# A change to a kernel

A Trainium2 kernel in Tile for eight cores. Each change is traced through the code before it is run; then its result is given, and at the end why.

## The inputs

From the reference program:

~~~python
D_MODEL = 1024
BATCH = 1
SEQ = 2048
DEPTH = 1
D_MIX = 2 * D_MODEL
GROUP_W = D_MIX // 4
HEAD_DIM = 64
N_HEADS_DIFF = GROUP_W // (2 * HEAD_DIM)
DIFF_V_DIM = 2 * HEAD_DIM
N_HEADS_SB = GROUP_W // HEAD_DIM
N_HEADS_FOX = GROUP_W // HEAD_DIM
N_HEADS_MEM = 4
MEM_HEAD_DIM = GROUP_W // N_HEADS_MEM
MEM_LEN = 256
NUM_BUCKETS = 32
MAX_DISTANCE = 128
BLOCK_Q = 128
EPS = 1e-6
NEG = -1e30
COL_SIZES = (GROUP_W, GROUP_W, GROUP_W, GROUP_W, GROUP_W, GROUP_W, GROUP_W, GROUP_W, GROUP_W, N_HEADS_FOX, GROUP_W, D_MIX)
D_IN_PROJ = sum(COL_SIZES)
COL_SPLITS = tuple(int(c) for c in np.cumsum(COL_SIZES)[:-1])
kernel_name = 'hybrid_diff_stickbreak_fox_mem_block'
_drawn_inputs = setup_float32
def setup_float32(seed: int = 0) -> dict:
    key = jax.random.key(0)
    ks = jax.random.split(key, 12)
    f32 = jnp.float32
    x = jax.random.normal(ks[0], (BATCH, SEQ, D_MODEL), f32)
    mem = jax.random.normal(ks[1], (BATCH, MEM_LEN, D_MODEL), f32)
    w_in = jax.random.normal(ks[2], (DEPTH, D_MODEL, D_IN_PROJ), f32) * D_MODEL ** -0.5
    b_forget = jax.random.uniform(ks[3], (DEPTH, N_HEADS_FOX), f32, minval=1.0, maxval=4.0)
    w_mem_kv = jax.random.normal(ks[4], (DEPTH, D_MODEL, 2 * GROUP_W), f32) * D_MODEL ** -0.5
    w_out = jax.random.normal(ks[5], (DEPTH, D_MIX, D_MODEL), f32) * D_MIX ** -0.5
    pre_norm = 1.0 + 0.05 * jax.random.normal(ks[6], (DEPTH, D_MODEL), f32)
    post_norm = 1.0 + 0.05 * jax.random.normal(ks[7], (DEPTH, D_MODEL), f32)
    mem_norm = 1.0 + 0.05 * jax.random.normal(ks[8], (DEPTH, D_MODEL), f32)
    diff_lambda = 0.1 * jax.random.normal(ks[9], (DEPTH, 4, HEAD_DIM), f32)
    diff_head_norm = 1.0 + 0.05 * jax.random.normal(ks[10], (DEPTH, DIFF_V_DIM), f32)
    rel_bias = 0.5 * jax.random.normal(ks[11], (NUM_BUCKETS, N_HEADS_DIFF), f32)
    return {'x': x, 'mem': mem, 'w_in': w_in, 'b_forget': b_forget, 'w_mem_kv': w_mem_kv,
            'w_out': w_out, 'pre_norm': pre_norm, 'post_norm': post_norm, 'mem_norm': mem_norm,
            'diff_lambda': diff_lambda, 'diff_head_norm': diff_head_norm, 'rel_bias': rel_bias}
def setup_float32(seed=0):
    import zlib
    import numpy as np
    out = dict(_drawn_inputs(seed))
    spreads = {}
    factors = {'mem_norm': 8.0, 'diff_lambda': 4.915, 'b_forget': 2.778, 'diff_head_norm': 8.0}
    for name, (base, spread) in spreads.items():
        noise = np.random.default_rng([zlib.crc32(name.encode()), seed]).standard_normal(out[name].shape)
        drawn = base * np.exp(spread * noise) if base else spread * noise
        out[name] = __import__('jax').numpy.asarray(drawn.astype(out[name].dtype))
    for name, factor in factors.items():
        out[name] = (out[name] * factor).astype(out[name].dtype)
    return out
def setup_inputs():
    return {k: jnp.asarray(v).astype(jnp.bfloat16) for k, v in setup_float32(0).items()}
~~~

## The kernel

This version passes the check below. Parts that the changes do not touch are left out, as marked.

~~~python
import math
import ml_dtypes
import numpy as np
import concourse.bass as bass
import concourse.tile as tile
from concourse import mybir
BF = mybir.dt.bfloat16
F32 = mybir.dt.float32
AF = mybir.ActivationFunctionType
OP = mybir.AluOpType
AX = mybir.AxisListType
ET = mybir.EngineType
GROUP = [list(range(8))]
NCH = 4
EPS = 1e-6
def input_shard_spec():
    return {"rel_bias": (None, ("core_a", "core_b"))}
def _bucket_table():
    n = np.arange(256)
    nf = np.maximum(n, 1).astype(np.float32)
    large = 16 + (np.log(nf / np.float32(16)) / np.float32(math.log(8.0)) * np.float32(16)).astype(np.int32)
    large = np.minimum(large, 31)
    bk = np.where(n < 16, n, large)
    oh = np.zeros((32, 384), np.float32)
    for d in range(256):
        oh[bk[d], d + 127] += 1.0
        oh[31, d + 127] -= 1.0
    return oh
def _consts():
    l = np.arange(128)[:, None]
    j = np.arange(128)[None, :]
    ident = (l == j).astype(np.float32)
    tri8 = np.where(l >= j, -8.0, 0.0).astype(np.float32)
    one8 = np.full((128, 128), -8.0, np.float32)
    strict = (j > l).astype(np.float32)
# ... lines 36 to 42 stand in the diff
    from contextlib import ExitStack
    with ExitStack() as st:
        _body(tc, nc, ins, outs, st)
def _body(tc, nc, ins, outs, st):
    x = ins["x"][0]
    mem = ins["mem"][0]
    w_in = ins["w_in"][0].rearrange("(k p) n -> p k n", p=128)
    w_kv = ins["w_mem_kv"][0].rearrange("(k p) n -> p k n", p=128)
    w_out = ins["w_out"][0]
    out = outs[0][0]
    pid = nc.partition_id()
    head = pid // 2
    par = pid % 2
    pool = st.enter_context(tc.sbuf_pool(name="const", bufs=1))
    work = st.enter_context(tc.sbuf_pool(name="work", bufs=1))
    gp = st.enter_context(tc.psum_pool(name="gp", bufs=3))
# ... lines 59 to 163 stand in the diff
    fB = [pool.tile([128, 512], BF, name=f"fB{c}") for c in range(NCH)]
    E = pool.tile([128, 256], BF, name="E")
    tz = nc.dram_tensor("tzscratch", [1, 384], BF)
# ... lines 167 to 190 stand in the diff
            ls = work.tile([128, 2], F32, name="ls")
            nc.vector.tensor_reduce(ls[:], l32[:], axis=AX.X, op=OP.add)
            le = work.tile([128, 2], F32, name="le")
            nc.scalar.activation(le[:], ls[:], AF.Exp)
# ... lines 195 to 223 stand in the diff
                nc.tensor.matmul(ps[:], w[:, k, :], hT[c][:, k, :], start=(k == 0), stop=(k == 7))
            nc.vector.tensor_copy(dst[:], ps[:])
        def proj_f(c):
            proj_qk(c, wf, fA[c])
            nc.sync.dma_start(out=fB[c][0:64, :], in_=fA[c][64:128, :])
            nc.sync.dma_start(out=fB[c][64:128, :], in_=fA[c][0:64, :])
        def proj_v(c, t):
            b = 4 * c + t
# ... lines 232 to 245 stand in the diff
            nc.vector.scalar_tensor_tensor(ab[:], xf[:, s], -1.0, xf[:, s], op0=OP.mult, op1=OP.min)
            lf = work.tile([128, 4], F32, name="lf")
            nc.scalar.activation(ab[:], ab[:], AF.Exp)
            nc.scalar.activation(ab[:], ab[:], AF.Ln, bias=1.0)
            nc.vector.tensor_scalar(lf[:], xf[:, s], 0.0, None, op0=OP.min)
            nc.vector.tensor_tensor(lf[:], lf[:], ab[:], op=OP.subtract)
            ps = gp.tile([128, 512], F32, name="g")
            nc.tensor.matmul(ps[:, 0:4], cumu, lf[:], start=True, stop=True)
            nc.tensor.matmul(ps[:, 4:8], ones32, lf[:], start=True, stop=True)
# ... lines 255 to 323 stand in the diff
            a = Cell()
            a.c = c
            a.S = work.tile([128, 512], BF, name="Ssum", bufs=2)
            nc.gpsimd.memset(a.S[:], 0.0)
            a.bias = work.tile([128, 16], F32, name="fbias", bufs=2)
            nb = 4 * c + 4
            nc.vector.tensor_scalar(a.bias[:, 0:nb], ccol[:, 0:nb], base[:, 4 * c + 2:4 * c + 3], -1.0, op0=OP.subtract, op1=OP.mult)
            a.accA = ap_.tile([128, 3, 129], F32, name="accA")
            a.accB = ap_.tile([128, 389], F32, name="accB")
# ... lines 333 to 335 left out
        def scores(a, b):
# ... lines 337 to 342 left out
            psD = gp.tile([128, 512], F32, name="g")
            psS = sp_.tile([128, 512], F32, name="s")
            psF = gp.tile([128, 512], F32, name="g")
            sl = slice(off, 512)
            nc.tensor.matmul(psD[:, sl], kA[kc][0:64, ko:ko + 128], qA[c][0:64, sl], start=True, stop=True)
            nc.tensor.matmul(psS[:, sl], kA[kc][64:128, ko:ko + 128], qA[c][64:128, sl], start=True, stop=True)
# ... lines 349 to 353 left out
            e1 = work.tile([128, 512], F32, name="e1", bufs=2)
            nc.scalar.activation(e1[:, sl], psS[:, sl], AF.Exp, scale=0.125)
            u.sp = work.tile([128, 512], BF, name="sp", bufs=3)
# ... lines 357 to 361 left out
            if i >= -1:
                es = 0 if i >= 0 else 128
                n = min(256 - es, 512 - off)
                nc.vector.tensor_tensor(u.pD[:, off:off + n], u.pD[:, off:off + n], E[:, es:es + n], op=OP.mult)
            u.pF = work.tile([128, 512], BF, name="pF", bufs=3)
            nc.scalar.activation(u.pF[:, sl], psF[:, sl], AF.Exp, bias=a.bias[:, b:b + 1], scale=0.125)
            if i >= 0:
                nc.vector.tensor_tensor(u.pF[:, off:off + 128], u.pF[:, off:off + 128], causal, op=OP.mult)
            return u
        def tri(u):
            a, sl = u.a, slice(u.off, 512)
            nc.tensor.matmul(u.psS[:, sl], tri8, u.sp[:, sl], start=False, stop=True, skip_group_check=True)
            lo = u.off + (128 if u.i >= 0 else 0)
            if lo < 512:
                nc.tensor.matmul(u.psS[:, lo:512], one8, a.S[:, lo:512], start=False, stop=True, skip_group_check=True)
            if u.b > 0:
                nc.vector.tensor_tensor(a.S[:, sl], a.S[:, sl], u.sp[:, sl], op=OP.add)
            u.pS = work.tile([128, 512], BF, name="pS", bufs=3)
            nc.scalar.activation(u.pS[:, sl], u.psS[:, sl], AF.Exp, scale=0.125)
            if u.i >= 0:
                nc.vector.tensor_tensor(u.pS[:, u.off:u.off + 128], u.pS[:, u.off:u.off + 128], strict, op=OP.mult)
        def acc_of(a, t):
            d = a.accA[:, t, :] if t < 3 else a.accB[:, 0:129]
            f = a.accB[:, 129 + 65 * t:194 + 65 * t]
            return d, f, a.accC[:, t, :]
        def pv(u):
            a, b = u.a, u.b
            for t in range(u.off // 128, 4):
                d, f, s = acc_of(a, t)
                ts = slice(t * 128, (t + 1) * 128)
                for key, o, p, v in ((("A" if t < 3 else "B"), d, u.pD, V[:, b, 0:129]),
                                     ("B", f, u.pF, V[:, b, 193:258]),
                                     ("C", s, u.pS, V[:, b, 129:193])):
                    nc.tensor.matmul(o, p[:, ts], v, start=(key not in a.started), stop=(b == 0), skip_group_check=True)
# ... lines 396 to 489 stand in the diff
            cells = list(range(4 * c + 3, -1, -1))
            us = []
            def step(i):
                if i == 0:
                    box["a"] = attn_begin(c)
                a = box["a"]
                if i < len(cells):
                    us.append(scores(a, cells[i]))
                if 0 <= i - 1 < len(cells):
                    tri(us[i - 1])
                if 0 <= i - 2 < len(cells):
                    pv(us[i - 2])
                if i == len(cells) + 1:
                    attn_end(a)
            return [lambda i=i: step(i) for i in range(len(cells) + 2)]
        def merge(a, b):
            na, nb = len(a), len(b)
            i = j = 0
            while i < na or j < nb:
                if j >= nb or (i < na and (i + 0.5) * nb <= (j + 0.5) * na):
                    a[i]()
                    i += 1
# ... lines 512 to 525 stand in the diff
~~~

## The check

Each version is built for the chip and then run in the instruction-level simulator with its race detector on. The run must end, and the outputs must be finite and agree with the reference within bounds. A version can fail by a data race, a semaphore race, a deadlock, NaN or inf, wrong values, a read of memory that it has not written, or a refusal by the build. The simulator fills memory that was never written with NaN and refuses most reads of bytes that still belong to an earlier tile. Tile gives a tile its slot at its first write; tiles of one tag take their slots in the order in which the code first writes them, while other ready work may be reordered; a deadlock over slots is found when the kernel is built. The race detector takes semaphore waits and drains, with what follows from them, as order. Queue order serves between TensorE's matmuls and transposes, except in the row-tile case below; on another engine it does not order a compute instruction's write after an earlier compute instruction's read, whatever the distance. It also counts as data races, when nothing orders them, two engines on one PSUM bank and 32-partition quadrant, reads included; two matmuls from different row tiles of one tiling mode into one bank and quadrant; and two Pool instructions in which different Q7 cores both read or both write the same 16 partitions, the cores being counted from each operand's start partition. A wait on an engine's compute instruction covers its earlier compute instructions. Most reads of SBUF or PSUM bytes last written under another tensor's name are refused, padding included.

## Change 1, to the kernel above

~~~diff
--- before.py
+++ after.py
@@ -36,7 +36,8 @@
     causal = (j >= l).astype(np.float32)
     cumu = (l <= j).astype(np.float32)
     ones = np.ones((128, 128), np.float32)
-    return (np.concatenate([ident, tri8, one8, strict, causal, ident[::-1]], axis=1).astype(ml_dtypes.bfloat16),
+    pairm = (l % 64 == j % 64).astype(np.float32)
+    return (np.concatenate([ident, tri8, one8, strict, causal, ident[::-1], pairm], axis=1).astype(ml_dtypes.bfloat16),
             np.concatenate([cumu, ones], axis=1))
 def kernel(tc, ins, outs):
     nc = tc.nc
@@ -59,105 +60,103 @@
     sp_ = st.enter_context(tc.psum_pool(name="spp", bufs=2))
     ap_ = st.enter_context(tc.psum_pool(name="app", bufs=1))
     nc.scalar.preload_act_table_set("natural_log_exp_and_others")
-    xt = [None] * NCH
-    for c in range(NCH):
-        xt[c] = pool.tile([128, 4, 1024], BF, name=f"xt{c}", tag="xt", bufs=2)
-    for t in range(4):
-        nc.sync.dma_start(out=xt[0][:, t, :], in_=x[t * 128:(t + 1) * 128, :])
+    xr = [pool.tile([128, 1024], BF, name=f"xr{j}") for j in range(2)]
+    for j in range(2):
+        for u in range(2):
+            nc.sync.dma_start(out=xr[j][u * 64:(u + 1) * 64, :], in_=x[bass.ds(pid * 64 + (2 * j + u) * 512, 64), :])
     cb_np, cst_np = _consts()
     cb_d = nc.inline_tensor(cb_np, name="cstb")
     cst_d = nc.inline_tensor(cst_np, name="cst")
     oh_d = nc.inline_tensor(_bucket_table(), name="ohb")
-    cb = pool.tile([128, 768], BF, name="cb")
+    cb = pool.tile([128, 896], BF, name="cb")
     nc.scalar.dma_start(out=cb[:], in_=cb_d[:, :])
+    gb = pool.tile([128, 16], BF, name="gb")
+    with nc.allow_non_contiguous_dma(reason="norm weights by partition"):
+        nc.scalar.dma_start(out=gb[:, 0:8], in_=ins["pre_norm"][0].rearrange("(k p) -> p k", p=128))
+        nc.scalar.dma_start(out=gb[:, 8:16], in_=ins["mem_norm"][0].rearrange("(k p) -> p k", p=128))
+    relb = pool.tile([32, 1], BF, name="relb")
+    nc.scalar.dma_start(out=relb[:], in_=ins["rel_bias"][:, :])
+    oh = pool.tile([32, 384], F32, name="oh")
+    nc.scalar.dma_start(out=oh[:], in_=oh_d[:, :])
     cst = pool.tile([128, 256], F32, name="cst")
-    nc.scalar.dma_start(out=cst[:], in_=cst_d[:, :])
     ident = cb[:, 0:128]
     tri8 = cb[:, 128:256]
     one8 = cb[:, 256:384]
     strict = cb[:, 384:512]
     causal = cb[:, 512:640]
     flip = cb[:, 640:768]
+    pair = cb[:, 768:896]
     cumu = cst[:, 0:128]
     ones32 = cst[:, 128:256]
-    gb = pool.tile([128, 8], BF, name="gb")
-    nc.scalar.dma_start(out=gb[:], in_=ins["pre_norm"][0].rearrange("(k p) -> p k", p=128))
-    g32 = pool.tile([128, 8], F32, name="g32")
-    nc.vector.tensor_copy(g32[:], gb[:])
+    g32 = pool.tile([128, 16], F32, name="g32")
     wk = pool.tile([128, 8, 128], BF, name="wk")
     wq = pool.tile([128, 8, 128], BF, name="wq")
     wf = pool.tile([128, 8, 128], BF, name="wf")
     wv = pool.tile([128, 8, 449], BF, name="wv")
     wm = pool.tile([128, 8, 256], BF, name="wm")
+    wkv = pool.tile([128, 8, 256], BF, name="wkv")
+    memx = pool.tile([32, 1024], BF, name="memx")
     c64 = lambda base: w_in[:, :, bass.ds(pid * 64 + base, 64)]
     c128 = lambda base: w_in[:, :, bass.ds(head * 128 + base, 128)]
-    g = nc.gpsimd
-    g.dma_start(out=wk[:, :, 0:64], in_=c64(512))
-    g.dma_start(out=wk[:, :, 64:128], in_=c64(2048))
-    g.dma_start(out=wq[:, :, 0:64], in_=c64(0))
-    g.dma_start(out=wq[:, :, 64:128], in_=c64(1536))
-    g.dma_start(out=wf[:, :, 0:64], in_=c64(3072))
-    g.dma_start(out=wf[:, :, 64:128], in_=c64(3584))
-    g.dma_start(out=wv[:, :, 0:128], in_=c128(1024))
-    g.dma_start(out=wv[:, :, 128:192], in_=c64(2560))
-    g.dma_start(out=wv[:, :, 192:256], in_=c64(4096))
-    g.dma_start(out=wv[:, :, 256:320], in_=c64(5128))
-    g.dma_start(out=wv[:, :, 320:384], in_=c64(5128 + 512))
-    g.dma_start(out=wv[:, :, 384:448], in_=c64(5128 + 1024))
+    ld = nc.sync.dma_start
+    ld(out=wk[:, :, 0:64], in_=c64(512))
+    ld(out=wk[:, :, 64:128], in_=c64(2048))
+    ld(out=wq[:, :, 0:64], in_=c64(0))
+    ld(out=wq[:, :, 64:128], in_=c64(1536))
+    ld(out=wf[:, :, 0:64], in_=c64(3072))
+    ld(out=wf[:, :, 64:128], in_=c64(3584))
+    ld(out=wv[:, :, 0:128], in_=c128(1024))
+    ld(out=wv[:, :, 128:192], in_=c64(2560))
+    ld(out=wv[:, :, 192:256], in_=c64(4096))
     with nc.allow_non_contiguous_dma(reason="one logit column"):
-        g.dma_start(out=wv[:, :, 448:449], in_=w_in[:, :, bass.ds(pid + 4608, 1)])
-    g.dma_start(out=wm[:, :, 0:128], in_=c128(4616))
-    g.dma_start(out=wm[:, :, 128:256], in_=c128(5128 + 1536))
-    relb = pool.tile([32, 1], BF, name="relb")
-    nc.scalar.dma_start(out=relb[:], in_=ins["rel_bias"][:, :])
-    oh = pool.tile([32, 384], F32, name="oh")
-    nc.scalar.dma_start(out=oh[:], in_=oh_d[:, :])
-    for c in range(1, NCH):
-        nc.sync.dma_start(out=xt[c][:], in_=x[c * 512:(c + 1) * 512, :].rearrange("(n p) m -> p n m", p=128))
-    memx = pool.tile([128, 2, 1024], BF, name="memx")
-    nc.sync.dma_start(out=memx[:], in_=mem.rearrange("(n p) m -> p n m", p=128))
-    mg = pool.tile([128, 8], BF, name="mg")
-    nc.sync.dma_start(out=mg[:], in_=ins["mem_norm"][0].rearrange("(k p) -> p k", p=128))
-    wkv = pool.tile([128, 8, 256], BF, name="wkv")
-    nc.sync.dma_start(out=wkv[:, :, 0:128], in_=w_kv[:, :, bass.ds(head * 128, 128)])
-    nc.sync.dma_start(out=wkv[:, :, 128:256], in_=w_kv[:, :, bass.ds(head * 128 + 512, 128)])
+        ld(out=wv[:, :, 256:257], in_=w_in[:, :, bass.ds(pid + 4608, 1)])
+    ld(out=wv[:, :, 257:321], in_=c64(5128))
+    ld(out=wv[:, :, 321:385], in_=c64(5128 + 512))
+    ld(out=wv[:, :, 385:449], in_=c64(5128 + 1024))
     bfb = pool.tile([128, 1], BF, name="bfb")
-    nc.sync.dma_start(out=bfb[:], in_=ins["b_forget"][0:1, bass.ds(pid, 1)].partition_broadcast(128))
+    ld(out=bfb[:], in_=ins["b_forget"][0:1, bass.ds(pid, 1)].partition_broadcast(128))
+    ld(out=cst[:], in_=cst_d[:, :])
+    ld(out=memx[:], in_=mem[bass.ds(pid * 32, 32), :])
+    ld(out=wkv[:, :, 0:128], in_=w_kv[:, :, bass.ds(head * 128, 128)])
+    ld(out=wkv[:, :, 128:256], in_=w_kv[:, :, bass.ds(head * 128 + 512, 128)])
+    ld(out=wm[:, :, 0:128], in_=c128(4616))
+    ld(out=wm[:, :, 128:256], in_=c128(5128 + 1536))
     dlb = pool.tile([128, 256], BF, name="dlb")
-    nc.sync.dma_start(out=dlb[:], in_=ins["diff_lambda"].rearrange("o a d -> o (a d)").partition_broadcast(128))
-    dhn = pool.tile([128, 128], BF, name="dhn")
-    nc.sync.dma_start(out=dhn[:], in_=ins["diff_head_norm"][0:1, :].partition_broadcast(128))
-    pnb = pool.tile([128, 1024], BF, name="pnb")
-    nc.sync.dma_start(out=pnb[:], in_=ins["post_norm"][0:1, :].partition_broadcast(128))
+    ld(out=dlb[:], in_=ins["diff_lambda"].rearrange("o a d -> o (a d)").partition_broadcast(128))
+    dhn = pool.tile([128, 1], BF, name="dhn")
+    with nc.allow_non_contiguous_dma(reason="norm weights by partition"):
+        ld(out=dhn[:], in_=ins["diff_head_norm"][0].rearrange("(p o) -> p o", o=1))
+    pnb = pool.tile([128, 512], BF, name="pnb")
+    for u in range(2):
+        ld(out=pnb[u * 64:(u + 1) * 64, :], in_=ins["post_norm"][0:1, u * 512:(u + 1) * 512].partition_broadcast(64))
     wo = pool.tile([128, 16, 1024], BF, name="wo")
-    nc.sync.dma_start(out=wo[:, 0:4, :], in_=w_out[0:512, :].rearrange("(k p) n -> p k n", p=128))
-    nc.sync.dma_start(out=wo[0:64, 4:12, :], in_=w_out[512:1024, :].rearrange("(k p) n -> p k n", p=64))
-    nc.sync.dma_start(out=wo[64:128, 4:12, :], in_=w_out[1024:1536, :].rearrange("(k p) n -> p k n", p=64))
-    nc.sync.dma_start(out=wo[:, 12:16, :], in_=w_out[1536:2048, :].rearrange("(k p) n -> p k n", p=128))
-    def fold(w, n, gv):
-        nc.vector.tensor_tensor(w[:], w[:], gv[:].unsqueeze(2).to_broadcast([128, 8, n]), op=OP.mult)
-    fold(wk, 128, g32)
-    fold(wq, 128, g32)
-    fold(wf, 128, g32)
-    fold(wv, 449, g32)
-    fold(wm, 256, g32)
+    ld(out=wo[:, 0:4, :], in_=w_out[0:512, :].rearrange("(k p) n -> p k n", p=128))
+    ld(out=wo[0:64, 4:12, :], in_=w_out[512:1024, :].rearrange("(k p) n -> p k n", p=64))
+    ld(out=wo[64:128, 4:12, :], in_=w_out[1024:1536, :].rearrange("(k p) n -> p k n", p=64))
+    ld(out=wo[:, 12:16, :], in_=w_out[1536:2048, :].rearrange("(k p) n -> p k n", p=128))
+    xo = [pool.tile([128, 512], BF, name=f"xo{c}") for c in range(NCH)]
+    for c in range(NCH):
+        for u in range(2):
+            ld(out=xo[c][u * 64:(u + 1) * 64, :], in_=x[bass.ds(pid * 64 + c * 512, 64), u * 512:(u + 1) * 512])
     bf32 = pool.tile([128, 1], F32, name="bf32")
-    nc.vector.tensor_copy(bf32[:], bfb[:])
     base = pool.tile([128, 17], F32, name="base")
     nc.vector.memset(base[:, 0:1], 0.0)
     zer = pool.tile([128, 16], F32, name="zer")
     nc.vector.memset(zer[:], 0.0)
+    epsc = pool.tile([128, 1], F32, name="epsc")
+    nc.vector.memset(epsc[:], EPS)
     xf = pool.tile([128, 16], F32, name="xf")
     ccol = pool.tile([128, 16], F32, name="ccol")
-    V = pool.tile([128, 16, 258], BF, name="V")
+    V = pool.tile([128, 16, 450], BF, name="V")
     nc.gpsimd.memset(V[:, :, 0:1], 1.0)
-    nc.gpsimd.memset(V[:, :, 257:258], 1.0)
-    G = pool.tile([128, 16, 128], BF, name="G")
-    send = [pool.tile([128, 8, 384], BF, name=f"send{s}") for s in range(2)]
-    recv = [pool.tile([128, 8, 384], BF, name=f"recv{s}") for s in range(2)]
-    mine = [pool.tile([128, 1024], BF, name=f"mine{s}") for s in range(2)]
-    hT = [pool.tile([128, 8, 512], BF, name=f"hT{c}", tag="hT", bufs=2) for c in range(NCH)]
-    hH = pool.tile([128, 8, 256], BF, name="hH")
+    G = pool.tile([128, 16, 256], BF, name="G")
+    send = [pool.tile([128, 8, 224], BF, name=f"send{s}") for s in range(NCH)]
+    recv = [pool.tile([128, 8, 224], BF, name=f"recv{s}") for s in range(NCH)]
+    mine = [pool.tile([128, 512], BF, name=f"mine{s}") for s in range(NCH)]
+    hTs = [pool.tile([128, 8, 128], BF, name=f"hTs{j}") for j in range(2)]
+    mTs = pool.tile([128, 8, 32], BF, name="mTs")
+    mT = pool.tile([128, 8, 256], BF, name="mT")
+    hT = [pool.tile([128, 8, 512], BF, name=f"hT{c}", tag="hT", bufs=4) for c in range(NCH)]
     qA = [pool.tile([128, 512], BF, name=f"qA{c}") for c in range(NCH)]
     kA = [pool.tile([128, 512], BF, name=f"kA{c}") for c in range(NCH)]
     fA = [pool.tile([128, 512], BF, name=f"fA{c}") for c in range(NCH)]
@@ -167,24 +166,57 @@
     with tc.manual_schedule(engines={ET.PE}):
         relb32 = pool.tile([32, 1], F32, name="relb32")
         neglam = pool.tile([128, 1], F32, name="neglam")
-        dhn32 = pool.tile([128, 128], F32, name="dhn32")
+        dhn32 = pool.tile([128, 1], F32, name="dhn32")
         kmT = pool.tile([128, 256], BF, name="kmT")
         vm = pool.tile([128, 2, 128], BF, name="vm")
+        def rsq(t):
+            nc.scalar.activation(t, t, AF.Ln)
+            nc.scalar.activation(t, t, AF.Exp, scale=-0.5)
+        def norm_rows(src, dst, n):
+            ss = work.tile([128, 1], F32, name="ss", bufs=3)
+            jk = work.tile([128, 1024], BF, name="jk", bufs=1)
+            nc.scalar.activation(jk[0:n, :], src, AF.Square, accum_out=ss[0:n, :])
+            nc.vector.tensor_scalar(ss[0:n, :], ss[0:n, :], 1.0 / 1024, EPS, op0=OP.mult, op1=OP.add)
+            rsq(ss[0:n, :])
+            nc.vector.tensor_scalar(dst, src, ss[0:n, 0:1], None, op0=OP.mult)
+        def hprep(j):
+            h = work.tile([128, 1024], BF, name="h", bufs=2)
+            norm_rows(xr[j][:], h[:], 128)
+            ps = gp.tile([128, 8, 128], BF, name="g")
+            for k in range(8):
+                nc.tensor.transpose(ps[:, k, :], h[:, k * 128:(k + 1) * 128], ident)
+            nc.vector.tensor_tensor(hTs[j][:], ps[:], g32[:, 0:8].unsqueeze(2).to_broadcast([128, 8, 128]), op=OP.mult)
+        def memprep():
+            h = work.tile([128, 1024], BF, name="h", bufs=2)
+            norm_rows(memx[:], h[0:32, :], 32)
+            ps = gp.tile([128, 8, 32], BF, name="g")
+            for k in range(8):
+                nc.tensor.transpose(ps[:, k, :], h[0:32, k * 128:(k + 1) * 128], ident[0:32, 0:32])
+            nc.vector.tensor_tensor(mTs[:], ps[:], g32[:, 8:16].unsqueeze(2).to_broadcast([128, 8, 32]), op=OP.mult)
+        def share(items):
+            outs_ = [o for o, i in items]
+            with tc.collective(replica_groups=GROUP, shared_outs=outs_, sems=len(items)) as cc:
+                incs = [cc.remote_dma_broadcast_einops(o, i, remote_sem=cc.sems[n], repeat="R p k f -> S p k R f") for n, (o, i) in enumerate(items)]
+                for n, (o, i) in enumerate(items):
+                    cc.wait_inc(cc.sems[n], incs[n], acquire=[o])
+        def share_h(j):
+            share([(hT[2 * j + u][:].rearrange("p k (r f) -> p k r f", r=8), hTs[j][:, :, u * 64:(u + 1) * 64]) for u in range(2)])
         def prep_misc():
             nc.vector.tensor_copy(relb32[:], relb[:])
             ps = gp.tile([128, 512], F32, name="g")
             nc.tensor.matmul(ps[0:1, 0:384], relb32[:], oh[:], start=True, stop=True)
-            er = work.tile([1, 384], F32, name="er")
-            nc.scalar.activation(er[:], ps[0:1, 0:384], AF.Exp)
             erb = work.tile([1, 384], BF, name="erb")
-            nc.vector.tensor_copy(erb[:], er[:])
+            nc.scalar.activation(erb[:], ps[0:1, 0:384], AF.Exp)
             nc.vector.memset(erb[:, 0:127], 0.0)
-            nc.sync.dma_start(out=tz[:, :], in_=erb[:])
+            nc.scalar.dma_start(out=tz[:, :], in_=erb[:])
             et = work.tile([128, 256], BF, name="et")
-            nc.sync.dma_start(out=et[:], in_=bass.AP(tz[:, :].tensor, 0, [[1, 128], [1, 256]]))
+            nc.scalar.dma_start(out=et[:], in_=bass.AP(tz[:, :].tensor, 0, [[1, 128], [1, 256]]))
+            return et
+        def prep_E(et):
             ps = gp.tile([128, 512], F32, name="g")
             nc.tensor.matmul(ps[:, 0:256], flip, et[:], start=True, stop=True)
             nc.vector.tensor_copy(E[:], ps[:, 0:256])
+        def prep_lam():
             l32 = work.tile([128, 2, 64], F32, name="l32")
             dv = dlb[:].rearrange("p (a b d) -> p a b d", a=2, b=2)
             nc.vector.tensor_tensor(l32[:], dv[:, :, 0, :], dv[:, :, 1, :], op=OP.mult)
@@ -195,29 +227,6 @@
             nc.vector.tensor_tensor(neglam[:], le[:, 1:2], le[:, 0:1], op=OP.subtract)
             nc.vector.tensor_scalar(neglam[:], neglam[:], -0.2, None, op0=OP.add)
             nc.vector.tensor_scalar(dhn32[:], dhn[:], 0.8, None, op0=OP.mult)
-        def rsq(t):
-            nc.scalar.activation(t[:], t[:], AF.Ln)
-            nc.scalar.activation(t[:], t[:], AF.Exp, scale=-0.5)
-        def gated(dst, gate, e):
-            nc.vector.tensor_tensor(dst, gate, e, op=OP.mult)
-        def norm_rows(src, dst):
-            ss = work.tile([128, 1], F32, name="ss", bufs=3)
-            jk = work.tile([128, 1024], BF, name="jk", bufs=1)
-            nc.scalar.activation(jk[:], src, AF.Square, accum_out=ss[:])
-            nc.vector.tensor_scalar(ss[:], ss[:], 1.0 / 1024, EPS, op0=OP.mult, op1=OP.add)
-            rsq(ss)
-            nc.vector.tensor_scalar(dst, src, ss[:, 0:1], None, op0=OP.mult)
-        def hprep(c, t):
-            h = work.tile([128, 1024], BF, name="h", bufs=2)
-            norm_rows(xt[c][:, t, :], h[:])
-            ps = gp.tile([128, 8, 128], BF, name="g")
-            for k in range(8):
-                nc.tensor.transpose(ps[:, k, :], h[:, k * 128:(k + 1) * 128], ident)
-            dst = hT[c][:, :, t * 128:(t + 1) * 128]
-            if t % 2 == 0:
-                nc.vector.tensor_copy(dst, ps[:])
-            else:
-                nc.scalar.copy(dst, ps[:])
         def proj_qk(c, w, dst):
             ps = gp.tile([128, 512], F32, name="g")
             for k in range(8):
@@ -232,14 +241,29 @@
             ps = gp.tile([128, 512], F32, name="g")
             for k in range(8):
                 nc.tensor.matmul(ps[:, 0:449], hT[c][:, k, t * 128:(t + 1) * 128], wv[:, k, :], start=(k == 0), stop=(k == 7))
-            nc.vector.tensor_copy(V[:, b, 1:257], ps[:, 0:256])
-            eg = work.tile([128, 192], F32, name="eg", bufs=2)
-            nc.scalar.activation(eg[:], ps[:, 256:448], AF.Exp, scale=-1.0)
-            nc.vector.tensor_scalar(xf[:, b:b + 1], ps[:, 448:449], bf32[:, 0:1], None, op0=OP.add)
-            nc.vector.tensor_scalar(eg[:], eg[:], 1.0, None, op0=OP.add)
-            nc.vector.reciprocal(eg[:], eg[:])
-            gated(send[c // 2][:, (c % 2) * 4 + t, 0:64], ps[:, 256:320], eg[:, 0:64])
-            gated(G[:, b, :], ps[:, 320:448], eg[:, 64:192])
+            nc.vector.tensor_copy(V[:, b, 1:450], ps[:, 0:449])
+            nc.vector.tensor_scalar(xf[:, b:b + 1], ps[:, 256:257], bf32[:, 0:1], None, op0=OP.add)
+            nc.vector.memset(V[:, b, 257:258], 1.0)
+        def sigm(dst, src, n):
+            e = work.tile([128, 768], F32, name="sge")
+            ev = e[:, 0:n]
+            if len(src.shape) == 3:
+                ev = ev.rearrange("p (a b) -> p a b", a=src.shape[1])
+            nc.scalar.activation(ev, src, AF.Exp, scale=-1.0)
+            nc.scalar.activation(ev, ev, AF.Ln, bias=1.0)
+            nc.scalar.activation(dst, ev, AF.Exp, scale=-1.0)
+        def gates(c):
+            bs = slice(4 * c, 4 * c + 4)
+            gv = V[:, bs, 258:450]
+            nc.vector.tensor_scalar(gv, gv, -43.0, None, op0=OP.max)
+            sg = work.tile([128, 4, 192], BF, name="sgo")
+            sigm(sg[:], gv, 768)
+            nc.vector.tensor_tensor(G[:, bs, 64:256], gv, sg[:], op=OP.mult)
+            nc.gpsimd.tensor_copy(G[:, bs, 0:64], G[:, bs, 64:128])
+            ps = gp.tile([128, 4, 128], BF, name="g")
+            for t in range(4):
+                nc.tensor.transpose(ps[:, t, :], G[:, 4 * c + t, 0:128], ident)
+            nc.vector.tensor_copy(send[c][:, :, 128:192], ps[:].rearrange("p t (r q) -> p (t r) q", r=2))
         def forget(c):
             s = slice(4 * c, 4 * c + 4)
             ab = work.tile([128, 4], F32, name="ab")
@@ -255,69 +279,70 @@
             nc.vector.tensor_tensor_scan(base[:, 4 * c + 1:4 * c + 5], ps[:, 4:8], zer[:, 0:4], base[:, 4 * c:4 * c + 1], op0=OP.add, op1=OP.add)
             nc.vector.tensor_tensor(ccol[:, s], ps[:, 0:4], base[:, s], op=OP.add)
         def mem_kv():
-            mT = work.tile([128, 8, 256], BF, name="mT")
-            m32 = work.tile([128, 8], F32, name="m32")
-            nc.vector.tensor_copy(m32[:], mg[:])
-            fold(wkv, 256, m32)
-            for t in range(2):
-                h = work.tile([128, 1024], BF, name="h", bufs=2)
-                norm_rows(memx[:, t, :], h[:])
-                ps = gp.tile([128, 8, 128], BF, name="g")
-                for k in range(8):
-                    nc.tensor.transpose(ps[:, k, :], h[:, k * 128:(k + 1) * 128], ident)
-                nc.vector.tensor_copy(mT[:, :, t * 128:(t + 1) * 128], ps[:])
             ps = gp.tile([128, 512], F32, name="g")
             for k in range(8):
                 nc.tensor.matmul(ps[:, 0:256], wkv[:, k, 0:128], mT[:, k, :], start=(k == 0), stop=(k == 7))
             nc.vector.tensor_copy(kmT[:], ps[:, 0:256])
+            ps = gp.tile([128, 512], F32, name="g")
             for t in range(2):
+                for k in range(8):
+                    nc.tensor.matmul(ps[:, t * 128:(t + 1) * 128], mT[:, k, t * 128:(t + 1) * 128], wkv[:, k, 128:256], start=(k == 0), stop=(k == 7))
+            nc.vector.tensor_copy(vm[:].rearrange("p a b -> p (a b)"), ps[:, 0:256])
+        msc = 128.0 ** -0.5
+        def mem_items(c):
+            st_ = {}
+            def hv(k):
+                return hT[c][:, k, :].rearrange("p (r a q) -> p r a q", a=2, q=32)[:, :, bass.ds(par, 1), :].rearrange("p r a q -> p r (a q)")
+            def qproj():
                 ps = gp.tile([128, 512], F32, name="g")
                 for k in range(8):
-                    nc.tensor.matmul(ps[:, 0:128], mT[:, k, t * 128:(t + 1) * 128], wkv[:, k, 128:256], start=(k == 0), stop=(k == 7))
-                nc.vector.tensor_copy(vm[:, t, :], ps[:, 0:128])
-        msc = 128.0 ** -0.5
-        def mem_attn(c):
-            hv = hT[c][:].rearrange("p k (t q) -> p k t q", t=4)[:, :, :, bass.ds(par * 64, 64)]
-            nc.gpsimd.tensor_copy(hH[:].rearrange("p k (t q) -> p k t q", t=4), hv)
-            ps = gp.tile([128, 512], F32, name="g")
-            for k in range(8):
-                nc.tensor.matmul(ps[:, 0:256], wm[:, k, 0:128], hH[:, k, :], start=(k == 0), stop=(k == 7))
-            mq = work.tile([128, 256], BF, name="mq")
-            nc.vector.tensor_copy(mq[:], ps[:, 0:256])
-            ps = gp.tile([128, 512], F32, name="g")
-            for k in range(8):
-                nc.tensor.matmul(ps[:, 0:256], wm[:, k, 128:256], hH[:, k, :], start=(k == 0), stop=(k == 7))
-            sg = work.tile([128, 256], F32, name="sg")
-            nc.scalar.activation(sg[:], ps[:, 0:256], AF.Exp, scale=-1.0)
-            nc.vector.tensor_scalar(sg[:], sg[:], 1.0, None, op0=OP.add)
-            nc.vector.reciprocal(sg[:], sg[:])
-            gated(sg[:], ps[:, 0:256], sg[:])
-            ps = gp.tile([128, 2, 256], F32, name="g")
-            for u in range(2):
-                nc.tensor.matmul(ps[:, u, :], mq[:, u * 128:(u + 1) * 128], kmT[:], start=True, stop=True)
-            mx = work.tile([128, 2], F32, name="mx")
-            nc.vector.tensor_reduce(mx[:], ps[:], axis=AX.X, op=OP.max)
-            nc.vector.tensor_scalar(mx[:], mx[:], -msc, None, op0=OP.mult)
-            den = work.tile([128, 2], F32, name="mden")
-            pe = work.tile([128, 2, 256], BF, name="mpe")
-            for u in range(2):
-                nc.scalar.activation(pe[:, u, :], ps[:, u, :], AF.Exp, bias=mx[:, u:u + 1], scale=msc, accum_out=den[:, u:u + 1])
-            nc.vector.reciprocal(den[:], den[:])
-            pn = work.tile([128, 2, 256], BF, name="mpn")
-            for u in range(2):
-                nc.vector.tensor_scalar(pn[:, u, :], pe[:, u, :], den[:, u:u + 1], None, op0=OP.mult)
-            pst = gp.tile([128, 2, 256], BF, name="g")
-            for u in range(2):
+                    nc.tensor.matmul(ps[:, 0:256], wm[:, k, 0:128], hv(k), start=(k == 0), stop=(k == 7))
+                mq = work.tile([128, 256], BF, name="mq")
+                nc.vector.tensor_copy(mq[:], ps[:, 0:256])
+                st_["mq"] = mq
+            def gproj():
+                ps = gp.tile([128, 512], F32, name="g")
+                for k in range(8):
+                    nc.tensor.matmul(ps[:, 0:256], wm[:, k, 128:256], hv(k), start=(k == 0), stop=(k == 7))
+                mgt = work.tile([128, 256], BF, name="mgt")
+                nc.vector.tensor_scalar(mgt[:], ps[:, 0:256], -43.0, None, op0=OP.max)
+                sg = work.tile([128, 256], BF, name="msg")
+                sigm(sg[:], mgt[:], 256)
+                nc.vector.tensor_tensor(mgt[:], mgt[:], sg[:], op=OP.mult)
+                st_["g"] = mgt
+            def score():
+                mq = st_["mq"]
+                ps = gp.tile([128, 2, 256], F32, name="g")
+                for u in range(2):
+                    nc.tensor.matmul(ps[:, u, :], mq[:, u * 128:(u + 1) * 128], kmT[:], start=True, stop=True)
+                mx = work.tile([128, 2], F32, name="mx")
+                nc.vector.tensor_reduce(mx[:], ps[:], axis=AX.X, op=OP.max)
+                nc.vector.tensor_scalar(mx[:], mx[:], -msc, None, op0=OP.mult)
+                den = work.tile([128, 2], F32, name="mden")
+                pe = work.tile([128, 2, 256], BF, name="mpe")
+                for u in range(2):
+                    nc.scalar.activation(pe[:, u, :], ps[:, u, :], AF.Exp, bias=mx[:, u:u + 1], scale=msc, accum_out=den[:, u:u + 1])
+                nc.vector.reciprocal(den[:], den[:])
+                for u in range(2):
+                    nc.vector.tensor_scalar(pe[:, u, :], pe[:, u, :], den[:, u:u + 1], None, op0=OP.mult)
+                st_["p"] = pe
+            def trans():
+                pn = st_["p"]
+                pst = gp.tile([128, 2, 256], BF, name="g")
+                for u in range(2):
+                    for kb in range(2):
+                        nc.tensor.transpose(pst[:, kb, u * 128:(u + 1) * 128], pn[:, u, kb * 128:(kb + 1) * 128], ident)
+                pT = work.tile([128, 2, 256], BF, name="mpT")
+                nc.vector.tensor_copy(pT[:], pst[:])
+                st_["pT"] = pT
+            def pvm():
+                pT = st_["pT"]
+                ps = gp.tile([128, 512], F32, name="g")
                 for kb in range(2):
-                    nc.tensor.transpose(pst[:, kb, u * 128:(u + 1) * 128], pn[:, u, kb * 128:(kb + 1) * 128], ident)
-            pT = work.tile([128, 2, 256], BF, name="mpT")
-            nc.vector.tensor_copy(pT[:], pst[:])
-            ps = gp.tile([128, 512], F32, name="g")
-            for kb in range(2):
-                nc.tensor.matmul(ps[:, 0:256], vm[:, kb, :], pT[:, kb, :], start=(kb == 0), stop=(kb == 1))
-            tt = (c % 2) * 4
-            nc.vector.tensor_tensor(send[c // 2][:, tt:tt + 4, 320:384], ps[:, 0:256].rearrange("p (t q) -> p t q", t=4),
-                                    sg[:].rearrange("p (t q) -> p t q", t=4), op=OP.mult)
+                    nc.tensor.matmul(ps[:, 0:256], vm[:, kb, :], pT[:, kb, :], start=(kb == 0), stop=(kb == 1))
+                nc.vector.tensor_tensor(send[c][:, :, 192:224], ps[:, 0:256].rearrange("p (r q) -> p r q", r=8),
+                                        st_["g"][:].rearrange("p (r q) -> p r q", r=8), op=OP.mult)
+            return [qproj, gproj, score, trans, pvm]
         class Cell:
             pass
         def attn_begin(c):
@@ -396,94 +421,91 @@
                     a.started.add(key)
         def attn_end(a):
             c = a.c
+            rd = work.tile([128, 8], F32, name="rd", bufs=2)
+            nc.vector.reciprocal(rd[:, 0:3], a.accA[:, :, 0:1])
+            nc.vector.reciprocal(rd[:, 3:4], a.accB[:, 0:1])
+            nc.vector.reciprocal(rd[:, 4:8], a.accB[:, 129:389].rearrange("p (t f) -> p t f", t=4)[:, :, 64:65])
             for t in range(4):
                 d, f, s = acc_of(a, t)
                 b = 4 * c + t
-                rd = work.tile([128, 2], F32, name="rd", bufs=4)
-                nc.vector.reciprocal(rd[:, 0:1], d[:, 0:1])
-                nc.vector.reciprocal(rd[:, 1:2], f[:, 64:65])
-                tt = (c % 2) * 4 + t
-                nc.vector.tensor_scalar(send[c // 2][:, tt, 64:192], d[:, 1:129], rd[:, 0:1], None, op0=OP.mult)
-                y = work.tile([128, 128], BF, name="y", bufs=2)
-                nc.vector.tensor_tensor(y[:, 0:64], s, G[:, b, 0:64], op=OP.mult)
-                nc.vector.scalar_tensor_tensor(y[:, 64:128], f[:, 0:64], rd[:, 1:2], G[:, b, 64:128], op0=OP.mult, op1=OP.mult)
-                ps = gp.tile([128, 128], BF, name="g")
-                nc.tensor.transpose(ps[:], y[:], ident)
-                nc.vector.tensor_copy(send[c // 2][:, tt, 192:320], ps[:])
+                y = work.tile([128, 256], BF, name="y", bufs=2)
+                nc.scalar.activation(y[:, 0:128], d[:, 1:129], AF.Copy, scale=rd[:, t:t + 1])
+                nc.vector.tensor_tensor(y[:, 128:192], s, G[:, b, 128:192], op=OP.mult)
+                nc.vector.scalar_tensor_tensor(y[:, 192:256], f[:, 0:64], rd[:, 4 + t:5 + t], G[:, b, 192:256], op0=OP.mult, op1=OP.mult)
+                ps = gp.tile([128, 2, 128], BF, name="g")
+                for w in range(2):
+                    nc.tensor.transpose(ps[:, w, :], y[:, w * 128:(w + 1) * 128], ident)
+                nc.vector.tensor_copy(send[c][:, 2 * t:2 * t + 2, 0:128].rearrange("p r (w q) -> p w r q", w=2),
+                                      ps[:].rearrange("p w (r q) -> p w r q", r=2))
         def exchange(s):
             with tc.collective(replica_groups=GROUP, shared_outs=[recv[s][:]], sems=1) as cc:
                 (rs,) = cc.sems
                 inc = cc.remote_dma_broadcast_einops(recv[s][:], send[s][:], remote_sem=rs, rearrange="R P S F -> S P R F")
                 cc.wait_inc(rs, inc, acquire=[recv[s][:]])
-        def outproj(s):
-            r = recv[s]
-            xo = work.tile([128, 1024], BF, name="xo")
-            nc.sync.dma_start(out=xo[:], in_=x[bass.ds(pid * 128 + s * 1024, 128), :])
-            po = [gp.tile([128, 512], F32, name="g") for _ in range(2)]
-            first = [True, True]
-            def mm(lhsT, k, last=False):
+        def outproj_items(c):
+            r = recv[c]
+            rv = r[:].rearrange("p (h c) f -> p h c f", c=2)
+            st_ = {}
+            def prep():
+                o = work.tile([128, 4, 64], F32, name="o")
+                nc.vector.scalar_tensor_tensor(o[:], rv[:, :, 1, 0:64], neglam[:, 0:1], rv[:, :, 0, 0:64], op0=OP.mult, op1=OP.add)
+                sq = work.tile([128, 4, 64], BF, name="sq")
+                nc.vector.tensor_tensor(sq[:], o[:], o[:], op=OP.mult)
+                gd = work.tile([128, 4, 64], F32, name="gd")
+                for u in range(2):
+                    us = slice(u * 64, (u + 1) * 64)
+                    nc.vector.scalar_tensor_tensor(gd[us], o[us], dhn32[us, 0:1], rv[us, :, u, 128:192], op0=OP.mult, op1=OP.mult)
+                mc = work.tile([128, 4, 64], BF, name="mc")
+                nc.gpsimd.tensor_copy(mc[:].rearrange("p h (c q) -> p h c q", c=2), rv[:, :, :, 192:224])
+                st_["gd"], st_["mc"], st_["sq"] = gd, mc, sq
+            def mm(po, lhsT, k, first=False, last=False):
                 for n in range(2):
-                    nc.tensor.matmul(po[n][:], lhsT, wo[:, k, n * 512:(n + 1) * 512], start=first[n], stop=last)
-                    first[n] = False
-            o = work.tile([128, 4, 128], F32, name="o")
-            rv = r[:].rearrange("p (h c) f -> p h c f", c=2)
-            nc.vector.scalar_tensor_tensor(o[:], rv[:, :, 1, 64:192], neglam[:, 0:1], rv[:, :, 0, 64:192], op0=OP.mult, op1=OP.add)
-            sq = work.tile([128, 4, 128], F32, name="sq")
-            nc.vector.tensor_tensor(sq[:], o[:], o[:], op=OP.mult)
-            ss4 = work.tile([128, 4], F32, name="ss4")
-            nc.vector.tensor_reduce(ss4[:], sq[:], axis=AX.X, op=OP.add)
-            nc.vector.tensor_scalar(ss4[:], ss4[:], 1.0 / 128, EPS, op0=OP.mult, op1=OP.add)
-            rsq(ss4)
-            for h in range(4):
-                nc.vector.scalar_tensor_tensor(o[:, h, :], o[:, h, :], ss4[:, h:h + 1], dhn32[:], op0=OP.mult, op1=OP.mult)
-            yd = work.tile([128, 8, 64], BF, name="yd")
-            nc.vector.tensor_tensor(yd[:], o[:].rearrange("p h (c d) -> p (h c) d", c=2), r[:, :, 0:64], op=OP.mult)
-            for i in range(8):
-                mm(r[:, i, 192:320], 4 + i)
-            mc = work.tile([128, 8, 64], BF, name="mc")
-            nc.gpsimd.tensor_copy(mc[:], r[:, :, 320:384])
-            mcf = mc[:].rearrange("p a b -> p (a b)")
-            for h in range(4):
-                mm(mcf[:, h * 128:(h + 1) * 128], 12 + h)
-            pt = gp.tile([128, 4, 128], BF, name="g")
-            ydf = yd[:].rearrange("p a b -> p (a b)")
-            for h in range(4):
-                nc.tensor.transpose(pt[:, h, :], ydf[:, h * 128:(h + 1) * 128], ident)
-            dT = work.tile([128, 4, 128], BF, name="dT")
-            nc.vector.tensor_copy(dT[:], pt[:])
-            for h in range(4):
-                mm(dT[:, h, :], h, last=(h == 3))
-            ss = work.tile([128, 2], F32, name="oss")
-            jk = work.tile([128, 1024], BF, name="jk", bufs=1)
-            for n in range(2):
-                nc.scalar.activation(jk[:, 0:512], po[n][:], AF.Square, accum_out=ss[:, n:n + 1])
-            rs = work.tile([128, 1], F32, name="ors")
-            nc.vector.tensor_tensor(rs[:], ss[:, 0:1], ss[:, 1:2], op=OP.add)
-            nc.vector.tensor_scalar(rs[:], rs[:], 1.0 / 1024, EPS, op0=OP.mult, op1=OP.add)
-            rsq(rs)
-            f = work.tile([128, 1024], BF, name="of")
-            for n in range(2):
-                ns = slice(n * 512, (n + 1) * 512)
-                nc.vector.scalar_tensor_tensor(f[:, ns], po[n][:], rs[:, 0:1], pnb[:, ns], op0=OP.mult, op1=OP.mult)
-                nc.vector.tensor_tensor(mine[s][:, ns], f[:, ns], xo[:, ns], op=OP.add)
-        def gather(s):
-            ev = [pool.tile([128, 8, 512], BF, name=f"ev{s}{n}", tag="xt", bufs=2) for n in range(2)]
-            with tc.collective(replica_groups=GROUP, shared_outs=[ev[0][:], ev[1][:]], sems=2) as cc:
-                incs = [cc.remote_dma_broadcast_einops(ev[n][:], mine[s][:, n * 512:(n + 1) * 512], remote_sem=cc.sems[n], repeat="R p f -> S p R f") for n in range(2)]
-                for n in range(2):
-                    cc.wait_inc(cc.sems[n], incs[n], acquire=[ev[n][:]])
-            for n in range(2):
-                nc.sync.dma_start(out=out[s * 1024:(s + 1) * 1024, n * 512:(n + 1) * 512].rearrange("(r p) f -> p r f", p=128), in_=ev[n][:])
+                    nc.tensor.matmul(po[n * 64:(n + 1) * 64, :], lhsT, wo[:, k, n * 512:(n + 1) * 512], start=first, stop=last, skip_group_check=True)
+            def part1():
+                ms = gp.tile([128, 256], F32, name="g")
+                nc.tensor.matmul(ms[:], one8, st_["sq"][:].rearrange("p h q -> p (h q)"), start=True, stop=True)
+                rs = work.tile([128, 256], F32, name="rsd")
+                nc.scalar.activation(rs[:], ms[:], AF.Ln, bias=epsc[:, 0:1], scale=-1.0 / 1024)
+                nc.scalar.activation(rs[:], rs[:], AF.Exp, scale=-0.5)
+                yd = work.tile([128, 256], BF, name="yd")
+                nc.vector.tensor_tensor(yd[:], st_["gd"][:].rearrange("p h q -> p (h q)"), rs[:], op=OP.mult)
+                po = gp.tile([128, 512], F32, name="g")
+                for i in range(8):
+                    mm(po, r[:, i, 64:128], 4 + i, first=(i == 0))
+                for h in range(4):
+                    mm(po, st_["mc"][:, h, :], 12 + h)
+                for h in range(4):
+                    mm(po, yd[:, h * 64:(h + 1) * 64], h, last=(h == 3))
+                ss = work.tile([128, 1], F32, name="oss")
+                jk = work.tile([128, 1024], BF, name="jk", bufs=1)
+                nc.scalar.activation(jk[:, 0:512], po[:], AF.Square, accum_out=ss[:])
+                ssb = work.tile([128, 2], BF, name="ssb")
+                nc.vector.tensor_copy(ssb[:, 0:1], ss[:])
+                nc.vector.tensor_tensor(ssb[:, 1:2], ss[:], ssb[:, 0:1], op=OP.subtract)
+                pt = gp.tile([128, 2], F32, name="g")
+                nc.tensor.matmul(pt[:, 0:1], pair, ssb[:, 0:1], start=True, stop=False)
+                nc.tensor.matmul(pt[:, 0:1], pair, ssb[:, 1:2], start=False, stop=True)
+                rs2 = work.tile([128, 1], F32, name="ors")
+                nc.scalar.activation(rs2[:], pt[:, 0:1], AF.Ln, bias=epsc[:, 0:1], scale=1.0 / 1024)
+                nc.scalar.activation(rs2[:], rs2[:], AF.Exp, scale=-0.5)
+                f = work.tile([128, 512], F32, name="of")
+                nc.vector.scalar_tensor_tensor(f[:], po[:], rs2[:, 0:1], pnb[:], op0=OP.mult, op1=OP.mult)
+                nc.vector.tensor_tensor(mine[c][:], f[:], xo[c][:], op=OP.add)
+            return [prep, part1]
+        def gather(c):
+            ev = pool.tile([128, 8, 512], BF, name=f"ev{c}", tag="hT", bufs=4)
+            with tc.collective(replica_groups=GROUP, shared_outs=[ev[:]], sems=1) as cc:
+                inc = cc.remote_dma_broadcast_einops(ev[:], mine[c][:], remote_sem=cc.sems[0], repeat="R p f -> S p R f")
+                cc.wait_inc(cc.sems[0], inc, acquire=[ev[:]])
+            ov = out[c * 512:(c + 1) * 512, :].rearrange("(r p) (u f) -> u p r f", p=64, u=2)
+            for u in range(2):
+                (nc.sync if u == 0 else nc.scalar).dma_start(out=ov[u], in_=ev[u * 64:(u + 1) * 64])
         def proj_items(c):
-            its = []
-            for t in range(4):
-                its.append(lambda t=t: hprep(c, t))
-            its.append(lambda: proj_qk(c, wk, kA[c]))
-            its.append(lambda: proj_qk(c, wq, qA[c]))
-            its.append(lambda: proj_f(c))
+            its = [lambda: proj_qk(c, wk, kA[c]), lambda: proj_qk(c, wq, qA[c]), lambda: proj_f(c)]
             for t in range(4):
                 its.append(lambda t=t: proj_v(c, t))
             its.append(lambda: forget(c))
+            its.append(lambda: gates(c))
             return its
         def attn_items(c):
             box = {}
@@ -512,14 +534,27 @@
                 else:
                     b[j]()
                     j += 1
+        nc.vector.tensor_copy(g32[:], gb[:])
+        hprep(0)
+        share_h(0)
+        et = prep_misc()
+        hprep(1)
+        share_h(1)
+        nc.vector.tensor_copy(bf32[:], bfb[:])
         for f in proj_items(0):
             f()
-        prep_misc()
+        prep_E(et)
+        memprep()
+        share([(mT[:].rearrange("p k (r f) -> p k r f", r=8), mTs[:])])
         merge(attn_items(0), proj_items(1))
-        merge(attn_items(1), proj_items(2) + [mem_kv, lambda: mem_attn(0), lambda: mem_attn(1)])
+        prep_lam()
+        merge(attn_items(1), proj_items(2) + [mem_kv] + mem_items(0))
         exchange(0)
-        merge(attn_items(2), proj_items(3) + [lambda: mem_attn(2)])
-        merge(attn_items(3), [lambda: mem_attn(3), lambda: outproj(0), lambda: gather(0)])
+        merge(attn_items(2), proj_items(3) + mem_items(1))
         exchange(1)
-        outproj(1)
-        gather(1)
+        merge(attn_items(3), mem_items(2) + [lambda: exchange(2)] + mem_items(3) + outproj_items(0) + [lambda: gather(0)] + outproj_items(1) + [lambda: gather(1)]
+              + outproj_items(2) + [lambda: gather(2)])
+        exchange(3)
+        for f in outproj_items(3):
+            f()
+        gather(3)
~~~

### Trace

1. Hunks in order.
 - `_consts`: adds `pairm`, so `cb` becomes [128, 896].
 - Loads: `xt` becomes `xr`, 64 rows per chunk and core; `memx` has 32 rows; weight loads move from `nc.gpsimd` to `nc.sync`; `wv` is reordered; `fold` goes; `xo` is loaded up front.
 - Tiles: `V` has 450 columns, `G` 256, `send`/`recv`/`mine` four each, `hT` bufs=4, new `hTs`, `mTs`, `mT`, `epsc`.
 - Prep: new `share`, `share_h`, `memprep`, `prep_E`, `prep_lam`.
 - `proj_v`, `gates`, `mem_items`: new gate path, and dynamic slices of `hT` as moving operand.
 - `attn_end`, `outproj_items`, `gather`: transposed diff output, `po` in two partition halves, `ev` on tag `hT`.
 - Driver: new order of collectives.

2. Do the tokens agree? `xr[j]` takes x rows pid·64+(2j+u)·512. `share_h` writes `hT[2j+u]` as (r f), with f=64: token r·64+f of chunk 2j+u. First trip: j=0, u=0, chunk 0. Last: j=1, u=1, chunk 3. `mT` has 8·32=256 columns. `xo` uses pid·64+c·512, and `gather` writes `(r p)` with p=64. They agree.

3. Do the V columns agree? `V[:, b, 1:450]` gets `ps[:, 0:449]`: diff V at 1..128, stick V at 129..192, fox V at 193..256, logit at 257, gates at 258..449. `nc.vector.memset(V[:, b, 257:258], 1.0)` then replaces the logit, after `xf` took it from PSUM. `pv` reads 0:129, 193:258 and 129:193, so both ones columns are present. Tile orders the two Vector writes by their overlap.

4. Gates: `G[:, bs, 64:256]` holds diff, stick and fox gates; the Pool copy duplicates diff into 0:64. The transpose puts the diff gate on partitions 0–63 and 64–127. `gd[us]` reads rank 2h+u on half u; `o[us]`, `dhn32[us]` and `rv[us]` start on the same partition. The clamp at −43 keeps Exp near 5e18, finite. No fault.

5. Is `po` cleared by its second half? Both halves use K=128, outputs on partitions 0–63 and 64–127. The Trainium skill's PSUM page states that the zero region is the bank times the written quadrants. Quadrants 0–1 and 2–3 are disjoint, so each `first=(i == 0)` clears only its own half. There is no second row tile. Sixteen matmuls per half follow, the last with `h == 3`.

6. Output values: `one8` gives −8·Σsq, scale −1/1024 makes Σ/128, plus EPS from `epsc`. `pair` adds the two halves' sums; the high and low parts in `ssb` keep precision. `r[:, i, 64:128]` holds stick on 0–63 and fox on 64–127, matching `wo[:, 4+i]`. Memory: par picks 32 of 64 tokens, and `mc` joins (c q) to 64. Values agree.

7. PSUM slots: gp 3, spp 2, app 3, in all 8 banks. The largest new tile, [128, 8, 128] BF, is 2048 bytes. In `part1`, `ms` is freed by the Ln, `po` and `pt` live together, and `pt` frees before `po`. Three slots suffice; no cycle appears.

8. Tag `hT`: four chunks fill four slots, `ev0`..`ev3` follow. `ev0` needs `hT[0]` released; its last reader is `mem_items(0)` in the attention of chunk 1, before `gather(0)`. `ev3` follows `mem_items(3)`. No cycle.

9. First writes: `g32` is copied before `hprep(0)`; `mTs` and `mT` are whole before `mem_kv`; `send[c]` columns 0:128, 128:192 and 192:224 are all written before `exchange(c)`. For c=2, `mem_items(2)` precedes `exchange(2)`. Closed.

10. Does SBUF hold it? Large tiles grew: `hT` 16384 to 32768 bytes, V 8256 to 14400, G 4096 to 8192, `send`+`recv` 24576 to 28672. A sum per partition is needed.
 Const pool: xr 4096, cb 1792, oh 1536, cst 1024, wk+wq+wf 6144, wv 7184, wm 4096, wkv 4096, memx 2048, dlb 512, pnb 1024, wo 32768, xo 4096, V 14400, G 8192, send 14336, recv 14336, mine 4096, hTs 4096, mTs 512, mT 4096, hT 32768, qA/kA/fA/fB 16384, E+kmT+vm 1536. Total 185168; small tiles add some hundred bytes.

11. Work pool: jk 2048, h 4096, erb 768, et 512, l32 512, sge 3072, sgo 1536, mq+mgt+msg 1536, mpe+mpT 2048, Ssum 2048, fbias 128, e1 4096, sp 3072, pF 3072, pS 3072, y 1024, o 1024, sq 512, gd 1024, mc 512, rsd 1024, yd 512, of 2048. Total 39296. The tile of `u.pD` is among left-out lines; one buffer is at least 1024.
 Sum: 185168 + 39296 = 224464 before `pD` and small tiles.

12. Against which limit? The Trainium skill's SBUF page gives 224 KiB (229376) physical, and about 208 KiB (212992) after the 16 KiB descriptor scratch. 224464 exceeds 212992 by 11472 bytes without `pD`. Could the scratch go away since the loads left `nc.gpsimd`? No printed line sets that, and the page counts the reserve per chip, not per kernel.

13. Does the same count agree with the passing code? Const there: xt 16384, hT 16384, hH 4096, send+recv 24576, V 8256, G 4096, wo 32768, weights 21520, memx 4096, q/k/f 16384, mine 4096, the rest near 9000: about 161600. Work: about 47000 without `pD`, about 50000 with three buffers. The total is near 211700, just under 212992. So the count fits the 208 KiB limit for the passing version and leaves no room for 16 KiB of growth.

14. Could lifetimes share slots across tags, such as `xr` with `wo`? Apart from the chunks and `ev0`..`ev3` on tag `hT`, each name has its own tag in two pools open to the end, and without `offset=` sharing is only within a tag. The removed `xt` and `hH` are already deducted.

15. Operands: `reciprocal(rd[:, 0:3], a.accA[:, :, 0:1])` pairs [128,3] with [128,3,1]; element counts match. The dynamic moving operand `hv(k)` is [128, 8, 32] against 256 output columns. The Trainium skill does not say how the builder treats either; no verdict rests on them.

16. Weighing: dataflow, PSUM groups and slot order close. The SBUF total stands above the usable 208 KiB on every schedule and is met at build, before any run. The remaining doubt is whether the build gives the scratch back, where the total would barely fit 224 KiB. The forecast is a refusal for lack of space.

Verdict before the run: the build refuses it (chance of passing: 35 in 100).

### Result

The version was refused by the build.

~~~text
ValueError: Not enough space for pool "work" with 41.8125 kb per partition, max_allocated=0 in MemoryType.SB. There was 26.375 kb per partition left
Pool allocated at kernel.py:71
~~~

## Trying a fix

Steps 10 to 12 found the excess. Pool "work" needs 41.8125 kb (step 11 without `pD` and padding), and the const pool leaves 26.375, so 15.4375 kb, or 15808 bytes, must go. Slots shared between tiles whose uses never overlap supply it, leaving the new collectives as written.

~~~diff
--- before.py
+++ after.py
@@ -93,7 +93,7 @@
     wq = pool.tile([128, 8, 128], BF, name="wq")
     wf = pool.tile([128, 8, 128], BF, name="wf")
-    wv = pool.tile([128, 8, 449], BF, name="wv")
+    wv = pool.tile([128, 8, 449], BF, name="wv", tag="wv", bufs=1)
     wm = pool.tile([128, 8, 256], BF, name="wm")
-    wkv = pool.tile([128, 8, 256], BF, name="wkv")
+    wkv = pool.tile([128, 8, 256], BF, name="wkv", tag="wkv", bufs=1)
     memx = pool.tile([32, 1024], BF, name="memx")
     c64 = lambda base: w_in[:, :, bass.ds(pid * 64 + base, 64)]
@@ -130,13 +130,10 @@
     for u in range(2):
         ld(out=pnb[u * 64:(u + 1) * 64, :], in_=ins["post_norm"][0:1, u * 512:(u + 1) * 512].partition_broadcast(64))
-    wo = pool.tile([128, 16, 1024], BF, name="wo")
+    wo = pool.tile([128, 12, 1024], BF, name="wo")
+    wt = pool.tile([128, 4, 1024], BF, name="wt", tag="wv", bufs=1)
     ld(out=wo[:, 0:4, :], in_=w_out[0:512, :].rearrange("(k p) n -> p k n", p=128))
     ld(out=wo[0:64, 4:12, :], in_=w_out[512:1024, :].rearrange("(k p) n -> p k n", p=64))
     ld(out=wo[64:128, 4:12, :], in_=w_out[1024:1536, :].rearrange("(k p) n -> p k n", p=64))
-    ld(out=wo[:, 12:16, :], in_=w_out[1536:2048, :].rearrange("(k p) n -> p k n", p=128))
-    xo = [pool.tile([128, 512], BF, name=f"xo{c}") for c in range(NCH)]
-    for c in range(NCH):
-        for u in range(2):
-            ld(out=xo[c][u * 64:(u + 1) * 64, :], in_=x[bass.ds(pid * 64 + c * 512, 64), u * 512:(u + 1) * 512])
+    xo = pool.tile([128, 4, 512], BF, name="xo", tag="wkv", bufs=1)
     bf32 = pool.tile([128, 1], F32, name="bf32")
     base = pool.tile([128, 17], F32, name="base")
@@ -377,5 +374,5 @@
                 nc.tensor.matmul(psF[:, sl], fA[kc][64:128, ko:ko + 128], fB[c][64:128, sl], start=True, stop=True)
             u.psS = psS
-            e1 = work.tile([128, 512], F32, name="e1", bufs=2)
+            e1 = work.tile([128, 512], F32, name="e1", tag="h", bufs=2)
             nc.scalar.activation(e1[:, sl], psS[:, sl], AF.Exp, scale=0.125)
             u.sp = work.tile([128, 512], BF, name="sp", bufs=3)
@@ -461,5 +458,7 @@
             def mm(po, lhsT, k, first=False, last=False):
                 for n in range(2):
-                    nc.tensor.matmul(po[n * 64:(n + 1) * 64, :], lhsT, wo[:, k, n * 512:(n + 1) * 512], start=first, stop=last, skip_group_check=True)
+                    ns = slice(n * 512, (n + 1) * 512)
+                    wr = wo[:, k, ns] if k < 12 else wt[:, k - 12, ns]
+                    nc.tensor.matmul(po[n * 64:(n + 1) * 64, :], lhsT, wr, start=first, stop=last, skip_group_check=True)
             def part1():
                 ms = gp.tile([128, 256], F32, name="g")
@@ -489,7 +488,7 @@
                 nc.scalar.activation(rs2[:], pt[:, 0:1], AF.Ln, bias=epsc[:, 0:1], scale=1.0 / 1024)
                 nc.scalar.activation(rs2[:], rs2[:], AF.Exp, scale=-0.5)
-                f = work.tile([128, 512], F32, name="of")
+                f = work.tile([128, 512], F32, name="of", tag="jk", bufs=1)
                 nc.vector.scalar_tensor_tensor(f[:], po[:], rs2[:, 0:1], pnb[:], op0=OP.mult, op1=OP.mult)
-                nc.vector.tensor_tensor(mine[c][:], f[:], xo[c][:], op=OP.add)
+                nc.vector.tensor_tensor(mine[c][:], f[:], xo[:, c, :], op=OP.add)
             return [prep, part1]
         def gather(c):
@@ -552,4 +551,8 @@
         exchange(0)
         merge(attn_items(2), proj_items(3) + mem_items(1))
+        ld(out=wt[:], in_=w_out[1536:2048, :].rearrange("(k p) n -> p k n", p=128))
+        for c in range(NCH):
+            for u in range(2):
+                ld(out=xo[u * 64:(u + 1) * 64, c, :], in_=x[bass.ds(pid * 64 + c * 512, 64), u * 512:(u + 1) * 512])
         exchange(1)
         merge(attn_items(3), mem_items(2) + [lambda: exchange(2)] + mem_items(3) + outproj_items(0) + [lambda: gather(0)] + outproj_items(1) + [lambda: gather(1)]
~~~

The savings are 4096 bytes for `xo` on `wkv`, 4096 for `e1` on `h`, 2048 for `of` on `jk`, and about 7200 for `wt` on `wv`: 17440 against 15808. Each earlier tile has its last use in the code before the later tile's first write, so no slot cycle appears. The main risk is a fault that the refusal hid, such as the shapes given to `reciprocal`, the dynamic operand `hv(k)` or the new collectives. Chance of passing: 66 in 100.

The patched version passed the check.

The run confirms that the shared slots free enough space, and that the fault was space alone; it tests no saving singly, and the patched version was not run on a chip. It cures the fault and keeps the collectives, but gives up the early loads of `xo` and the last quarter of `wo`. On the tag `jk` the tiles alternate: each chunk's `part1` writes a new `jk` tile after the previous chunk's `of`. Each has its last use before the next one's first write, so this makes no slot cycle either.

## Why change 1 failed

Without `offset=`, every slot of every open SBUF pool counts per partition at once, whether or not its tile is still in use; only tiles of one tag share slots. The Trainium skill's SBUF page gives about 208 KiB as usable, and the message's figures agree with it. The four slots of `hT` alone did not cause the excess: they take the 32768 bytes that two slots of `xt` and two of `hT` took before. Padded, "const" grows by 23648 bytes, from 162176 to 185824, mainly through `V`, `G`, `send` and `recv`, and the new `xr`, `hTs`, `mT` and `xo`. "work" shrinks by only 7776, so the pools ask for 15872 bytes more than in the passing version, which had almost no room left.

On a chip. The build refuses this version, so no program exists and nothing reaches a chip.

The trace in hindsight. Steps 10 to 12 decided it and hold: 185168, 39296 and the excess of 11472 without `pD` and small tiles all recount. Step 13's "about 161600" and "near 211700" are rounded low: padded, and with three `pD` buffers (likely), the printed tiles give 162176 and 212768, still just under 212992, so its conclusion stands. Step 11 rested on left-out lines for `u.pD`, "at least 1024"; padded, the printed tiles of "work" give 39744, and three buffers of 1024 (likely) make the 42816 asked for. The open doubt of steps 12 and 16, whether the 16 KiB scratch comes back once the weight loads leave `nc.gpsimd`, is settled: the printed tiles of "const", 185824, and the 27008 bytes left make 212832, about 208 KiB, whereas the whole 229376 would have held both pools. Step 15's dynamic operand `hv(k)` and the `reciprocal` shapes stand unchanged in the patched version, and the check accepted both.

To carry over. When a change adds slots or tiles, or widens tiles, in a nearly full kernel, add up every open SBUF pool in bytes against about 208 KiB per partition on trn2, deducting the 16 KiB scratch even if no load is issued from `nc.gpsimd` any more.
